# A change to a kernel

A Trainium2 kernel in Tile. Each change is traced through the code before it is run; then its result is given, and at the end why.

## The inputs

From the reference program:

~~~python
D_MODEL = 1024
BATCH = 1
SEQ = 2048
DEPTH = 1
CHUNK = 64
A_HEADS = 4
A_HEAD_DIM = 64
A_WIDTH = A_HEADS * A_HEAD_DIM
SGU_BLOCK = 128
B_WIDTH = 256
CONV_WIDTH = 31
C_HEADS = 8
C_HEAD_DIM = 64
C_WIDTH = C_HEADS * C_HEAD_DIM
DECAY_LORA = 64
ICLR_LORA = 64
MIX_WIDTH = A_WIDTH + B_WIDTH + C_WIDTH
PLE_DIM = 256
C_SHIFT_COLS = 3 * C_WIDTH + DECAY_LORA + ICLR_LORA
IN_COLS = 3 * A_WIDTH + 3 * B_WIDTH + C_SHIFT_COLS + C_WIDTH
RMS_EPS = 1e-6
LN_EPS = 1e-5
GN_EPS = 64e-5
DECAY_SCALE = math.exp(-0.5)
kernel_name = "hybrid_sgu_conformer_rwkv7_stream"
_drawn_inputs = setup_inputs
def setup_inputs(seed: int = 0) -> dict:
    key = jax.random.key(seed)
    ks = jax.random.split(key, 40)
    f32 = jnp.float32
    def nrm(k, shape, scale):
        return jax.random.normal(k, shape, f32) * scale
    def gain(k, shape):
        return 1.0 + 0.05 * jax.random.normal(k, shape, f32)
    L = DEPTH
    return {
        'x': nrm(ks[0], (BATCH, SEQ, D_MODEL), 1.0),
        'p': nrm(ks[1], (DEPTH, BATCH, SEQ, PLE_DIM), 1.0),
        'pre_norm_g': gain(ks[2], (L, D_MODEL)),
        'w_in': nrm(ks[3], (L, D_MODEL, IN_COLS), D_MODEL ** -0.5),
        'sgu_ln_g': gain(ks[4], (L, A_WIDTH)),
        'sgu_ln_b': nrm(ks[5], (L, A_WIDTH), 0.01),
        'sgu_w': nrm(ks[6], (L, A_HEADS, SGU_BLOCK, SGU_BLOCK), SGU_BLOCK ** -0.5),
        'sgu_b': 1.0 + nrm(ks[7], (L, A_HEADS, SGU_BLOCK), 0.1),
        'conv_w': nrm(ks[8], (L, CONV_WIDTH, B_WIDTH), CONV_WIDTH ** -0.5),
        'conv_b': nrm(ks[9], (L, B_WIDTH), 0.01),
        'conv_ln_g': gain(ks[10], (L, B_WIDTH)),
        'conv_ln_b': nrm(ks[11], (L, B_WIDTH), 0.01),
        'pw_w': nrm(ks[12], (L, B_WIDTH, B_WIDTH), B_WIDTH ** -0.5),
        'pw_b': nrm(ks[13], (L, B_WIDTH), 0.01),
        'shift_mu': jax.random.uniform(ks[14], (L, C_SHIFT_COLS), f32),
        'w0': nrm(ks[15], (L, C_WIDTH), 0.5),
        'w_up': nrm(ks[16], (L, DECAY_LORA, C_WIDTH), 0.5 * DECAY_LORA ** -0.5),
        'a0': nrm(ks[17], (L, C_WIDTH), 0.5),
        'a_up': nrm(ks[18], (L, ICLR_LORA, C_WIDTH), 0.5 * ICLR_LORA ** -0.5),
        'k_k': 0.85 + nrm(ks[19], (L, C_WIDTH), 0.05),
        'k_a': gain(ks[20], (L, C_WIDTH)),
        'r_k': nrm(ks[21], (L, C_HEADS, C_HEAD_DIM), 0.1),
        'lnx_g': gain(ks[22], (L, C_WIDTH)),
        'lnx_b': nrm(ks[23], (L, C_WIDTH), 0.01),
        'w_out': nrm(ks[24], (L, MIX_WIDTH, D_MODEL), MIX_WIDTH ** -0.5),
        'post_norm_g': gain(ks[25], (L, D_MODEL)),
        'ple_w': nrm(ks[26], (L, PLE_DIM, D_MODEL), PLE_DIM ** -0.5),
        'ple_gate_w': nrm(ks[27], (L, D_MODEL, D_MODEL), D_MODEL ** -0.5),
        'ple_gate_b': nrm(ks[28], (L, D_MODEL), 0.01),
    }
def setup_inputs(seed=0):
    import zlib
    import numpy as np
    out = dict(_drawn_inputs(seed))
    spreads = {}
    factors = {'sgu_ln_g': 4.287,
     'sgu_ln_b': 46.773,
     'conv_b': 8.0,
     'conv_ln_g': 4.609,
     'conv_ln_b': 59.558,
     'pw_b': 40.9,
     'k_k': 64.0,
     'lnx_b': 30.131,
     'ple_gate_b': 43.271,
     'sgu_b': 4.385,
     'w_up': 4.712,
     'k_a': 5.031,
     'lnx_g': 6.005}
    for name, (base, spread) in spreads.items():
        noise = np.random.default_rng([zlib.crc32(name.encode()), seed]).standard_normal(out[name].shape)
        drawn = base * np.exp(spread * noise) if base else spread * noise
        out[name] = __import__('jax').numpy.asarray(drawn.astype(out[name].dtype))
    for name, factor in factors.items():
        out[name] = (out[name] * factor).astype(out[name].dtype)
    return out
~~~

## The kernel

This version passes the check below. Parts that the changes do not touch are left out, as marked.

~~~python
import heapq
import math
from collections import defaultdict, deque
from contextlib import ExitStack
import concourse.bass as bass
import concourse.tile as tile
from concourse import mybir
from concourse.masks import make_identity
from concourse._compat import with_exitstack
F32 = mybir.dt.float32
F32R = mybir.dt.float32r
AF = mybir.ActivationFunctionType
ALU = mybir.AluOpType
AX = mybir.AxisListType
T = 2048
D = 1024
HT = 1024
DECAY = math.exp(-0.5)
RMS_EPS = 1e-6
LN_EPS = 1e-5
GN_EPS = 64e-5
V_PRE, V_MU, V_W0, V_A0, V_KK, V_KA, V_RK, V_LG, V_LB = 0, 8, 21, 25, 29, 33, 37, 41, 45
V_CB, V_CG, V_CBB, V_PB, V_SG, V_CW = 49, 51, 53, 55, 57, 59
V_N = 59 + 62
BUFS = {"L": 11, "mk": 7, "inv": 5, "w": 6, "jk": 1, "pg": 1, "yc": 2, "yn": 1, "h": 2}
@with_exitstack
def hybrid_kernel(ctx, tc, x, w_in, vecs, wup, pw_w, sgu_wt, sgu_lnb, sgu_b,
                  w_out, post_g, p_t, ple_w, gate_w, gate_b, out):
    nc = tc.nc
    sb = ctx.enter_context(tc.tile_pool(name="sb", bufs=1))
    psp = ctx.enter_context(tc.tile_pool(name="ps", bufs=1, space=bass.MemoryType.PSUM))
    dr = ctx.enter_context(tc.tile_pool(name="dr", bufs=1, space=bass.MemoryType.DRAM))
    ab_s = dr.tile([4, 128, T], F32, name="ab_s")
    ar_s = dr.tile([32, 128, 4, 128], F32, name="ar_s")
    bk_s = dr.tile([32, 128, 4, 2, 64], F32, name="bk_s")
    v_s = dr.tile([T, 2, 4, 64], F32, name="v_s")
    bo_s = dr.tile([4, 128, T], F32, name="bo_s")
    sg_s = dr.tile([4, 128, T], F32, name="sg_s")
    mx_s = dr.tile([T, D], F32, name="mx_s")
    uid = [0]
    def nm(s):
        uid[0] += 1
        return f"{s}{uid[0]}"
    def new(tag, shape=(128, 1024), dt=F32):
        return sb.tile(list(shape), dt, tag=tag, bufs=BUFS[tag], name=nm(tag))
    def at(v):
        tc.cur_priority = int(v * 1000)
    def run(streams):
        heap = []
        for i, g in enumerate(streams):
            heapq.heappush(heap, (next(g), i, g))
        while heap:
            t, i, g = heapq.heappop(heap)
            at(t)
            try:
                heapq.heappush(heap, (next(g), i, g))
            except StopIteration:
                pass
    def zps():
        return psp.tile([128, 1024], F32, tag="z", bufs=2, name=nm("z"))
    def mps(shape=(128, 512), tag="m"):
        return psp.tile(list(shape), F32, tag=tag, bufs=2, name=nm(tag))
    ident = sb.tile([128, 128], F32, name="ident")
    make_identity(nc, ident)
    ones64 = sb.tile([128, 128], F32R, name="ones64")
    onesm = sb.tile([128, 128], F32R, name="onesm")
    mask = sb.tile([128, 128], F32, name="mask")
# ... lines 68 to 73 left out
    for lo in (0, 64):
# ... lines 75 to 83 left out
    tinit = sb.tile([128, 16, 32], F32, name="tinit")
    pick = new("inv", (128, 16, 32))
    nc.gpsimd.memset(tinit, 0.0)
    for dup in range(2):
# ... lines 88 to 93 left out
        else:
            sel = sb.tile([128, 1], F32, name="sel")
# ... lines 96 to 108 left out
    vc = sb.tile([128, V_N], F32, name="vc")
    nc.scalar.copy(vc, vps)
    om = sb.tile([128, 17], F32, name="om")
# ... lines 112 to 115 left out
    def col(i):
        return vc[:, i:i + 1]
    epsr = sb.tile([128, 3], F32, name="epsr")
# ... lines 119 to 121 left out
    warm = sb.tile([128, 1], F32, name="warm")
    nc.scalar.activation(warm, epsr[:, 0:1], AF.Sqrt)
    one1 = sb.tile([1, 64], F32, name="one1")
# ... lines 125 to 149 left out
    zl = sb.tile([128, 13], F32, name="zl")
    halo = sb.tile([128, 2, 30], F32, name="halo")
    nc.gpsimd.memset(halo, 0.0)
    pc = sb.tile([128, 32, 4], F32, name="pc")
    def rstd(dst, src, scale, eps_col, n):
        nc.scalar.activation(dst, src, AF.Sqrt, scale=scale, bias=epsr[:, eps_col:eps_col + 1])
        nc.vector.reciprocal(dst, dst)
    def norm_h(g):
        ssq = sb.tile([128, 4], F32, tag="ssq", bufs=2, name=nm("ssq"))
# ... lines 159 to 165 left out
        rs = sb.tile([128, 4], F32, tag="rs", bufs=2, name=nm("rs"))
# ... lines 167 to 170 left out
    def parts(src):
        hl = [new("mk", dt=F32R) for _ in range(2)]
        nc.scalar.copy(hl[0], src)
        nc.gpsimd.tensor_tensor(out=hl[1], in0=src, in1=hl[0], op=ALU.subtract)
        return hl
    def sums(ps, ones, hls, sl):
        n = 0
        for hl in hls:
            for t in hl:
                nc.tensor.matmul(ps, lhsT=ones, rhs=t[:, sl], start=(n == 0), stop=(n == 2 * len(hls) - 1))
                n += 1
    def recip(t):
        for g in range(4):
            nc.vector.reciprocal(t[:, g * 256:(g + 1) * 256], t[:, g * 256:(g + 1) * 256])
    def build_h(xt):
        h = new("h", (128, 2, 8, 512), F32R)
        for k in range(8):
            tp = mps()
            for i in range(4):
                nc.tensor.transpose(tp[:, i * 128:(i + 1) * 128], xt[i][:, k * 128:(k + 1) * 128], ident)
            nc.scalar.activation(h[:, 0, k, :], tp, AF.Identity, scale=col(V_PRE + k))
            nc.vector.scalar_tensor_tensor(out=h[:, 1, k, :], in0=tp, scalar=col(V_PRE + k),
                                           in1=h[:, 0, k, :], op0=ALU.mult, op1=ALU.subtract)
        return h
    def load_w(ct):
        wr = new("w")
        nc.sync.dma_start(out=wr, in_=w_in[ct])
        ws = [new("w", dt=F32R) for _ in range(2)]
        nc.scalar.copy(ws[0], wr)
        nc.gpsimd.tensor_tensor(out=ws[1], in0=wr, in1=ws[0], op=ALU.subtract)
        return ws
    def gemm1(z, ws, h, g):
        n = 0
        for k in range(8):
            for a, b in ((0, 0), (0, 1), (1, 0)):
                nc.tensor.matmul(z[:, g * 512:(g + 1) * 512], lhsT=ws[a][:, k * 128:(k + 1) * 128],
                                 rhs=h[:, b, k, :], start=(n == 0), stop=(n == 23))
                n += 1
                yield 0.216
    def gemm(z, ws, h, g):
        for _ in gemm1(z, ws, h, g):
            pass
    def shift(j, half, z, tag="L"):
        o = new(tag)
        nc.scalar.activation(o, z, AF.Identity, scale=om[:, j:j + 1])
        nc.vector.scalar_tensor_tensor(out=o[:, 1:], in0=z[:, :HT - 1], scalar=col(V_MU + j), in1=o[:, 1:],
                                       op0=ALU.mult, op1=ALU.add)
        if half == 1:
            nc.vector.scalar_tensor_tensor(out=o[:, 0:1], in0=zl[:, j:j + 1], scalar=col(V_MU + j),
                                           in1=o[:, 0:1], op0=ALU.mult, op1=ALU.add)
        else:
            nc.scalar.copy(zl[:, j:j + 1], z[:, HT - 1:HT])
        return o
    def ch(t):
        return t.rearrange("p (c s) -> p c s", s=64)
    ORDER = [2, 3, 8, 6, 9, 7, 24]
# ... lines 227 to 230 left out
    NG = len(ORDER)
    NT = 6
    TG = {ct: i for i, ct in enumerate(ORDER)}
    W, Z, H, X = {}, {}, {}, {}
    def s_weights():
        for half in range(2):
            for n, ct in enumerate(ORDER):
                if half == 0 or n < NG - NT + 2:
                    yield half * NG + (n - 2.5 if half or n > 1 else n * 0.1 - 0.95)
                    W[half, ct] = load_w(ct)
    def s_x():
        for half in range(2):
            for g in range(2):
                yield half * (NG - 3.5) + 0.1 * g - 1
                X[2 * half + g] = norm_h(2 * half + g)
# ... lines 246 to 265 left out
    def s_lora(half, st):
        b0 = half * NG
        yield b0 + TG[24] + 0.1
        zz = Z[half, 24]
        at(b0 + TG[24] - 5)
        o = shift(12, half, zz, "mk")
        wa = new("pg")
        nc.scalar.activation(wa[0:64, :], o[0:64, :], AF.Tanh)
        nc.vector.tensor_copy(out=wa[64:128, :], in_=o[64:128, :])
        st["wa"] = wa
# ... lines 276 to 296 left out
    def s_prep(half, p, st):
# ... lines 298 to 304 left out
        for g in range(2):
# ... lines 306 to 311 left out
            nc.tensor.matmul(lp, lhsT=wup_t[64:128, p * 128:(p + 1) * 128],
                             rhs=wa[64:128, g * 512:(g + 1) * 512], start=True, stop=True)
            nc.scalar.activation(ic[:, g * 512:(g + 1) * 512], lp, AF.Sigmoid, bias=col(V_A0 + p))
        ep = new("L", (128, 16, 65))
        nc.vector.tensor_tensor_scan(ep.rearrange("p c s -> p (c s)"), rst.rearrange("p c s -> p (c s)"),
                                     sw.rearrange("p c s -> p (c s)"), 0.0, ALU.mult, ALU.add)
        em = new("L")
        nc.scalar.activation(ch(em), ep[:, :, 1:65], AF.Exp, scale=DECAY)
        nc.scalar.activation(ep, ep, AF.Exp, scale=-DECAY)
        nc.scalar.copy(pc[:, 16 * half:16 * half + 16, p], ep[:, :, 64])
        yield b0 + TG[12 + p] + 0.1
        at(b0 + TG[12 + p] - 5)
# ... lines 324 to 331 left out
        for g in range(2):
            sp = mps()
            sums(sp, ones64, [hl], slice(g * 512, (g + 1) * 512))
            nc.vector.tensor_scalar(out=rn[:, g * 512:(g + 1) * 512], in0=sp, scalar1=1e-12, scalar2=None,
                                    op0=ALU.max)
        nc.scalar.activation(rn, rn, AF.Sqrt)
# ... lines 338 to 344 left out
        for g in range(2):
            ar = new("L", (128, 8, 128))
            c8 = slice(8 * g, 8 * g + 8)
            nc.vector.scalar_tensor_tensor(out=ar[:, :, 0:64], in0=ch(rn)[:, c8], scalar=-1.0,
                                           in1=ep[:, c8, 0:64], op0=ALU.mult, op1=ALU.mult)
            nc.vector.tensor_tensor(out=ar[:, :, 64:128], in0=ch(rs_)[:, c8], in1=ep[:, c8, 1:65], op=ALU.mult)
            c0 = 16 * half + 8 * g
            nc.sync.dma_start(out=ar_s[c0:c0 + 8, :, p, :].rearrange("c p s -> p c s"), in_=ar)
        nc.gpsimd.tensor_tensor(out=rn, in0=rn, in1=ic, op=ALU.mult)
        nc.scalar.activation(ic, ic, AF.Identity, scale=col(V_KA + p), bias=om[:, 13 + p:14 + p])
# ... lines 355 to 358 left out
        for par in range(2):
            lo = 64 * par
            dst = bk_s[16 * half:16 * half + 16, lo:lo + 64, p, :, :].rearrange("c p k s -> p k c s")
            nc.sync.dma_start(out=dst[:, par], in_=ch(rn)[lo:lo + 64])
            nc.sync.dma_start(out=dst[:, 1 - par], in_=ch(em)[lo:lo + 64])
        vt = new("L")
        for g in range(2):
            tp = mps()
            for i in range(4):
                nc.tensor.transpose(tp[:, i * 128:(i + 1) * 128],
                                    vs_[:, g * 512 + i * 128:g * 512 + (i + 1) * 128], ident)
            nc.scalar.copy(vt[:, g * 512:(g + 1) * 512], tp)
        for par in range(2):
            nc.sync.dma_start(
                out=v_s[t0:t0 + HT, par, p, :].rearrange("(i t) d -> t i d", t=128),
                in_=vt.rearrange("t (i e d) -> t i e d", e=2, d=64)[:, :, par, :])
# ... lines 375 to 378 left out
        for g in range(2):
            sp = mps()
            sl = slice(g * 512, (g + 1) * 512)
            sums(sp, ones64, [hl], sl)
            nc.vector.tensor_tensor(out=vs_[:, sl], in0=sp, in1=vs_[:, sl], op=ALU.mult)
        nc.sync.dma_start(out=bo_s[p, :, t0:t0 + HT], in_=vs_)
    def silu_c(half, p):
        sg = new("pg")
        nc.scalar.activation(sg, Z[half, 25 + p], AF.Silu)
        nc.sync.dma_start(out=sg_s[p, :, half * HT:half * HT + HT], in_=sg)
    def s_silu(half):
        for p in range(4):
            b = half * NG + TG[25 + p]
            yield b + 0.1
            at(b - 5)
            silu_c(half, p)
    def s_sgu(half, st):
# ... lines 396 to 398 left out
        for ct in range(2):
            yield b0 + TG[2 + ct] + 0.1
            at(b0 + TG[2 + ct] - 5)
            o = new("mk")
            nc.scalar.copy(o, Z[half, 2 + ct])
            va.append(o)
        yield b0 + TG[3] + 0.5
        vn = [new("mk", (128, 4, 256)) for _ in range(2)]
        mv = sb.tile([128, 8, 2], F32, tag="mv", bufs=2, name=nm("mv"))
        for b2 in range(4):
            tp = mps((128, 2, 256))
            for i in range(2):
                for ct in range(2):
                    b = 2 * b2 + i
                    nc.tensor.transpose(tp[:, i, ct * 128:(ct + 1) * 128], va[ct][:, b * 128:(b + 1) * 128], ident)
            rs2 = sb.tile([128, 2], F32, tag="rs2", bufs=2, name=nm("rs2"))
            for i in range(2):
                bst = sb.tile([128, 6], F32, tag="st", bufs=4, name=nm("st"))
# ... lines 417 to 423 left out
        for ct in range(2):
            yield b0 + TG[4 + ct] + 0.1
            at(b0 + TG[4 + ct] - 5)
            ga = new("mk")
            nc.scalar.activation(ga, Z[half, 4 + ct], AF.Silu)
            yield b0 + TG[ct] + 0.1
            at(b0 + TG[ct] - 5)
            nc.vector.tensor_tensor(out=ga, in0=Z[half, ct], in1=ga, op=ALU.mult)
            yield b0 + TG[ct] + 0.5
            oa = new("mk")
            for g in range(2):
                mp = mps((128, 4, 128))
                for b in range(4):
                    for e in range(2):
                        hd = 2 * ct + e
                        nc.tensor.matmul(mp[64 * e:64 * e + 64, b, :],
                                         lhsT=vn[g][:, b, hd * 64:hd * 64 + 64], rhs=swt[:, hd, :],
                                         start=True, stop=True)
                og = oa.rearrange("p (g b t) -> p g b t", g=2, t=128)[:, g]
                nc.vector.scalar_tensor_tensor(out=og, in0=mp, scalar=col(V_SG + ct),
                                               in1=cmat[:, ct, :].unsqueeze(1).to_broadcast([128, 4, 128]),
                                               op0=ALU.mult, op1=ALU.add)
            nc.vector.tensor_tensor(out=oa, in0=oa, in1=ga, op=ALU.mult)
            nc.sync.dma_start(out=ab_s[ct, :, t0:t0 + HT], in_=oa)
    def s_pw(half, st):
        b0 = half * NG
# ... lines 450 to 453 left out
        for g in range(2):
            sl = slice(g * 512, (g + 1) * 512)
            mp = mps()
            sums(mp, onesm, hls, sl)
            for ct in range(2):
# ... lines 459 to 461 left out
        for ct in range(2):
            sq = new("mk")
            nc.scalar.activation(sq, cv[ct], AF.Square)
            hls.append(parts(sq))
        rb = new("mk")
        for g in range(2):
            sl = slice(g * 512, (g + 1) * 512)
            vp = mps()
            sums(vp, onesm, hls, sl)
            nc.scalar.activation(rb[:, sl], vp, AF.Sqrt, bias=epsr[:, 1:2])
# ... lines 472 to 483 left out
    def pw_in(half, ct, st):
        st["gb", ct] = gb = new("pg")
        nc.scalar.activation(gb, Z[half, 10 + ct], AF.Silu)
    def pw_out(half, ct, st):
        gb = st["gb", ct]
        for g in range(2):
            sl = slice(g * 512, (g + 1) * 512)
            pp = mps()
            for k in range(2):
                nc.tensor.matmul(pp, lhsT=pw_t[:, k, ct * 128:(ct + 1) * 128], rhs=st["cv", k][:, sl],
                                 start=(k == 0), stop=(k == 1))
                yield 0.86
            nc.vector.scalar_tensor_tensor(out=gb[:, sl], in0=pp, scalar=col(V_PB + ct), in1=gb[:, sl],
                                           op0=ALU.add, op1=ALU.mult)
        nc.sync.dma_start(out=ab_s[2 + ct, :, half * HT:half * HT + HT], in_=gb)
    S = []
    S += [s_weights(), s_x(), s_gemm(), s_silu(0), s_const()]
# ... lines 501 to 505 left out
    def split(dst_hi, dst_lo, src):
        nc.scalar.copy(dst_hi, src)
        nc.vector.tensor_tensor(out=dst_lo, in0=src, in1=dst_hi, op=ALU.subtract)
    run(S)
    P2 = 2 * NG - NT
    wo = []
    def load_wo(k):
        if k % 4 == 0:
            wo.append(new("h", (128, 2, 4, 1024), F32R))
        wr = new("w")
        nc.sync.dma_start(out=wr, in_=w_out[k * 128:(k + 1) * 128, :])
        nc.scalar.copy(wo[-1][:, 0, k % 4, :], wr)
        nc.gpsimd.tensor_tensor(out=wo[-1][:, 1, k % 4, :], in0=wr, in1=wo[-1][:, 0, k % 4, :], op=ALU.subtract)
    def tail():
        cts = ORDER[NG - NT:]
        for n, ct in enumerate(cts[:-2]):
            z = Z[1, ct] = zps()
            for g in range(2):
                yield from gemm1(z, W[1, ct], H[2 + g], g)
            if ct < 12:
                pw_in(1, ct - 10, st)
                yield from pw_out(1, ct - 10, st)
            else:
                silu_c(1, ct - 25)
            if n + 2 < NT:
                W[1, cts[n + 2]] = load_w(cts[n + 2])
        for ct in cts[-2:]:
            Z[1, ct] = zps()
        for g in range(2):
            for ct in cts[-2:]:
                yield from gemm1(Z[1, ct], W[1, ct], H[2 + g], g)
                if g == 1:
                    silu_c(1, ct - 25)
            for k in range(4):
                load_wo(4 * g + k)
        pg.append(new("pg"))
        nc.sync.dma_start(out=pg[0], in_=post_g.partition_broadcast(128))
    fq = deque()
    now = [0]
# ... lines 545 to 558 left out
    def fill(budget):
        at(P2 + 0.4 * now[0])
        mix(forced.pop(now[0], []), budget)
        now[0] += 1
    def pad(t):
        f = now[0]
        while fq and t > 0 and fq[0][0] <= f:
            try:
                c = next(fq[0][1])
                t -= c
                yield c
            except StopIteration:
                fq.popleft()
    def wait(t):
        yield from pad(t)
    def hot():
        at(P2 + 0.4 * now[0] - 8)
    def load_chunk(u, s, i):
        if i == 0:
            u.update({"ar": [], "bt": [], "bk": [], "uv": [], "mk": []})
        c = 4 * s + i
        arbt = new("L", (128, 2, 4, 128))
        nc.sync.dma_start(out=arbt[:, 0], in_=ar_s[c])
        if i % 2 == 0:
            u["bk2"] = new("L", (128, 2, 4, 128))
        bk = u["bk2"][:, i % 2]
        nc.sync.dma_start(out=bk, in_=bk_s[c].rearrange("p q k s -> p q (k s)"))
        u["ar"].append(arbt[:, 0])
        u["bt"].append(arbt[:, 1])
        u["bk"].append(bk)
    def load_v(u, s, j):
        c = 4 * s + 2 * j
        uv2 = new("L", (128, 2, 2, 256))
        for par in range(2):
            lo = 64 * par
            nc.gpsimd.memset(uv2[lo:lo + 64, :, par, :], 0.0)
            lo = 64 - lo
            for k in range(2):
                nc.sync.dma_start(out=uv2[lo:lo + 64, k, par, :],
                                  in_=v_s[(c + k) * 64:(c + k + 1) * 64, par].rearrange("t q d -> t (q d)"))
        u["uv"] += [uv2[:, 0], uv2[:, 1]]
    def scores(u, i):
        if i == 0:
            u["e1"] = new("inv", (128, 2, 16, 32))
        gd = u["e1"][:, 0]
        ar, bk, bt = u["ar"][i], u["bk"][i], u["bt"][i]
        mk = new("mk", (128, 2, 4, 128))
        u["mk"].append(mk)
        sp = [mps((128, 4, 128)) for _ in range(2)]
        for par in range(2):
            lo = 64 * par
            for p in range(4):
                nc.tensor.matmul(sp[par][:, p, :], lhsT=bk[lo:lo + 64, p, :], rhs=ar[lo:lo + 64, p, :],
                                 start=True, stop=True)
                yield 0.27
        for par in range(2):
            nc.vector.tensor_tensor(out=mk[:, par], in0=sp[par],
                                    in1=mask.unsqueeze(1).to_broadcast([128, 4, 128]), op=ALU.mult)
        for q in range(4):
            par, s0 = q // 2, 32 * (q % 2)
            nc.scalar.copy(gd[32 * q:32 * q + 32, 4 * i:4 * i + 4, :], mk[32 * q:32 * q + 32, par, :, s0:s0 + 32])
        tp = mps((128, 4, 128))
        for p in range(4):
            nc.tensor.transpose(tp[:, p, :], bk[:, p, :], ident)
            yield 0.22
        nc.scalar.copy(bt, tp)
    def inverse(u):
        gd, tmp2 = u["e1"][:, 0], u["e1"][:, 1]
        ml = new("inv", (128, 32, 32))
        nc.vector.transpose(out=ml.rearrange("l t s -> l (t s)"),
                            in_=gd.rearrange("p c t -> p t c").unsqueeze(2).to_broadcast([128, 32, 2, 16]))
        tl = gd
        nc.vector.tensor_copy(out=tl, in_=tinit)
        u["tt"] = tt = new("inv", (128, 16, 64))
        for q in (1, 3):
            nc.gpsimd.memset(tt[32 * q:32 * q + 32, :, 0:32], 0.0)
        for m in range(31, 0, -1):
            j0 = m // 2
            nj = 16 - j0
            tmp = tmp2
            nc.vector.tensor_tensor(out=tmp[:, :nj, :m], in0=tl[:, j0:, m:m + 1].to_broadcast([128, nj, m]),
                                    in1=ml[:, m, :m].unsqueeze(1).to_broadcast([128, nj, m]), op=ALU.mult)
            nc.vector.tensor_tensor(out=tl[:, j0:, :m], in0=tl[:, j0:, :m], in1=tmp[:, :nj, :m], op=ALU.add)
        tdn = new("inv", (128, 2, 16, 32))
        u["td"], u["tn"] = td, tn = tdn[:, 0], tdn[:, 1]
        nc.vector.transpose(out=td.rearrange("p c (j d) -> p j d c", d=2), in_=tl.rearrange("l j s -> l (j s)"))
        nc.vector.transpose(out=tn.rearrange("p c t -> p (c t)"), in_=td.rearrange("p c t -> p (c t)"))
        for q in range(4):
            s0 = 32 * (q % 2)
            nc.scalar.copy(tt[32 * q:32 * q + 32, :, s0:s0 + 32], td[32 * q:32 * q + 32])
    def below1(u):
        zp = mps((128, 16, 32))
        for cp in range(16):
            for par in range(2):
                lo = 64 * par
                nc.tensor.matmul(zp[lo + 32:lo + 64, cp, :], lhsT=u["mk"][cp // 4][lo:lo + 32, par, cp % 4, 32:64],
                                 rhs=u["tn"][lo:lo + 32, cp, :], start=True, stop=True, tile_position=(lo, lo + 32))
        u["zs"] = zs = u["e1"][:, 1]
        for par in range(2):
            lo = 64 * par + 32
            nc.scalar.copy(zs[lo:lo + 32], zp[lo:lo + 32])
        yield 1.1
    def below2(u):
        zs, td, tt = u["zs"], u["td"], u["tt"]
        tp = mps((128, 16, 32))
        for cp in range(16):
            for par in range(2):
                lo = 64 * par
                nc.tensor.matmul(tp[lo:lo + 32, cp, :], lhsT=zs[lo + 32:lo + 64, cp, :],
                                 rhs=td[lo + 32:lo + 64, cp, :], start=True, stop=True, tile_position=(lo + 32, lo))
        for par in range(2):
            lo = 64 * par
            nc.scalar.copy(tt[lo:lo + 32, :, 32:64], tp[lo:lo + 32])
        yield 1.1
    def chain(s, u, i, state, yc):
        c = 4 * s + i
        ar, uv, mk, bt = u["ar"][i], u["uv"][i], u["mk"][i], u["bt"][i]
        hot()
        ru = mps((128, 2, 256), tag="c")
        rp, up = ru[:, 0], ru[:, 1]
        for p in range(4):
            for par in range(2):
                lo = 64 * par
                o = rp[lo:lo + 64, p * 64:(p + 1) * 64]
                nc.tensor.matmul(o, lhsT=mk[:, par, p, 0:64], rhs=uv[:, par, p * 64:(p + 1) * 64],
                                 start=True, stop=False)
                nc.tensor.matmul(o, lhsT=ar[lo:lo + 64, p, 0:64], rhs=state[lo:lo + 64, p * 64:(p + 1) * 64],
                                 start=False, stop=True)
        rc = sb.tile([128, 256], F32, tag="rc", bufs=2, name=nm("rc"))
        nc.vector.tensor_copy(out=rc, in_=rp)
        fill(BUD)
        hot()
        tt = u["tt"]
        for p in range(4):
            for par in range(2):
                lo = 64 * par
                nc.tensor.matmul(up[lo:lo + 64, p * 64:(p + 1) * 64], lhsT=tt[lo:lo + 64, 4 * i + p, :],
                                 rhs=rc[lo:lo + 64, p * 64:(p + 1) * 64], start=True, stop=True)
        nc.vector.tensor_copy(out=uv[0:64, 0, :], in_=up[0:64, :])
        nc.scalar.copy(uv[64:128, 1, :], up[64:128, :])
        fill(BUD)
        hot()
        sy = mps((128, 2, 4, 64), tag="c")
        sp, yp = sy[:, 0].rearrange("p q d -> p (q d)"), sy[:, 1]
        for p in range(4):
            for par in range(2):
                lo = 64 * par
                nc.tensor.matmul(sp[lo:lo + 64, p * 64:(p + 1) * 64], lhsT=bt[:, p, lo:lo + 64],
                                 rhs=uv[:, par, p * 64:(p + 1) * 64], start=True, stop=True)
        st2 = sb.tile([128, 256], F32, tag="st2", bufs=3, name=nm("st2"))
        nc.vector.tensor_tensor(out=st2, in0=sp, in1=state, op=ALU.add)
        nc.vector.tensor_tensor(out=st2.rearrange("p (q d) -> p q d", d=64),
                                in0=st2.rearrange("p (q d) -> p q d", d=64),
                                in1=pc[:, c, :].unsqueeze(2).to_broadcast([128, 4, 64]), op=ALU.mult)
        fill(BUD)
        hot()
        for p in range(4):
            for par in range(2):
                lo = 64 * par
                o = yp[lo:lo + 64, p, :]
                nc.tensor.matmul(o, lhsT=state[lo:lo + 64, p * 64:(p + 1) * 64], rhs=ar[lo:lo + 64, p, 64:128],
                                 start=True, stop=False)
                nc.tensor.matmul(o, lhsT=uv[:, par, p * 64:(p + 1) * 64], rhs=mk[:, par, p, 64:128],
                                 start=False, stop=True)
        nc.scalar.copy(yc[:, :, 64 * (i % 2):64 * (i % 2) + 64], yp)
        return st2
    F = {}
    def norm1(t, yc):
        yn = new("yn", (128, 512))
        yk = mps()
        for p in range(4):
            nc.tensor.transpose(yk[:, p * 128:(p + 1) * 128], yc[:, p, :], ident)
        yield 0.43
        yv = yk.rearrange("t (h d) -> t h d", d=64)
        gmv = sb.tile([128, 8, 2], F32, tag="gmv", bufs=2, name=nm("gmv"))
        for h in range(8):
            st = sb.tile([128, 6], F32, tag="st", bufs=4, name=nm("st"))
            nc.vector.bn_stats(out=st, in_=yv[:, h, :])
            nc.vector.bn_aggr(out=gmv[:, h, :], in_=st)
        grs = sb.tile([128, 8], F32, tag="grs", bufs=2, name=nm("grs"))
        rstd(grs, gmv[:, :, 1], 1.0, 2, 8)
        yh = yn.rearrange("t (h d) -> t h d", d=64)
        nc.vector.tensor_tensor(out=yh, in0=yv, in1=gmv[:, :, 0:1].to_broadcast([128, 8, 64]), op=ALU.subtract)
        nc.gpsimd.tensor_tensor(out=yh, in0=yh, in1=grs.unsqueeze(2).to_broadcast([128, 8, 64]), op=ALU.mult)
        tsl = slice(t * 128, (t + 1) * 128)
        bs = new("w", (128, 2, 4, 128))
        nc.sync.dma_start(out=bs[:, 0], in_=bo_s[:, :, tsl].rearrange("q p t -> p q t"))
        nc.sync.dma_start(out=bs[:, 1], in_=sg_s[:, :, tsl].rearrange("q p t -> p q t"))
        oc = new("w", (128, 8, 128))
        nc.sync.dma_start(out=oc[:, 0:4, :], in_=ab_s[:, :, tsl].rearrange("q p t -> p q t"))
        F[t] = (yn, bs, oc)
    def norm2(t):
        yn, bs, oc = F[t]
        yt = mps((128, 4, 128))
        for p in range(4):
            nc.tensor.transpose(yt[:, p, :], yn[:, p * 128:(p + 1) * 128], ident)
        yield 0.43
        for p in range(4):
            nc.scalar.activation(oc[:, 4 + p, :], yt[:, p, :], AF.Identity, scale=col(V_LG + p),
                                 bias=col(V_LB + p))
        nc.gpsimd.tensor_tensor(out=oc[:, 4:8, :], in0=oc[:, 4:8, :], in1=bs[:, 0], op=ALU.add)
        nc.gpsimd.tensor_tensor(out=oc[:, 4:8, :], in0=oc[:, 4:8, :], in1=bs[:, 1], op=ALU.mult)
        oT = [new("w", (128, 8, 128), F32R) for _ in range(2)]
        nc.scalar.copy(oT[0], oc)
        nc.gpsimd.tensor_tensor(out=oT[1], in0=oc, in1=oT[0], op=ALU.subtract)
        F[t] = oT
    def outgemm(t):
# ... lines 766 to 768 left out
        for k in range(8):
            for nh in range(2):
                for n, (a, b) in enumerate(((0, 0), (0, 1), (1, 0))):
                    nc.tensor.matmul(mx[:, nh * 512:(nh + 1) * 512], lhsT=oT[a][:, k, :],
                                     rhs=wo[k // 4][:, b, k % 4, nh * 512:(nh + 1) * 512],
                                     start=(k == 0 and n == 0), stop=(k == 7 and n == 2))
                    yield 0.216
        jk = new("jk")
        sq = sb.tile([128, 1], F32, tag="sq1", bufs=2, name=nm("sq"))
        nc.scalar.activation(jk, mx, AF.Square, accum_out=sq)
        rstd(sq, sq, 1.0 / D, 0, 1)
        nc.vector.scalar_tensor_tensor(out=jk, in0=mx, scalar=sq, in1=pg[0], op0=ALU.mult, op1=ALU.mult)
        nc.sync.dma_start(out=mx_s[tsl, :], in_=jk)
    gw, gbt = {}, []
    def load_gate(k):
        if k == 10:
            gbb = new("L")
            nc.sync.dma_start(out=gbb, in_=gate_b.partition_broadcast(128))
            gbt.append(gbb)
            return
        if k == 4:
            gw["h"] = new("h", (128, 2, 4, 1024), F32R)
        if 4 <= k < 8:
            hl = [gw["h"][:, j, k - 4, :] for j in range(2)]
        else:
            hl = [new("mk" if k == 8 or k == 9 and j == 0 else "L", dt=F32R) for j in range(2)]
        wr = new("w")
        src = gate_w[k * 128:(k + 1) * 128, :] if k < 8 else ple_w[(k - 8) * 128:(k - 7) * 128, :]
        nc.sync.dma_start(out=wr, in_=src)
        split(hl[0], hl[1], wr)
        gw[k] = hl
    G = {}
    def gate_in(i):
        tsl = slice(i * 128, (i + 1) * 128)
        x2 = new("inv")
        nc.sync.dma_start(out=x2, in_=mx_s[tsl, :])
        xi = new("inv")
        nc.sync.dma_start(out=xi, in_=x[tsl, :])
        nc.vector.tensor_tensor(out=x2, in0=x2, in1=xi, op=ALU.add)
        pt = new("yn", (128, 2, 128))
        nc.sync.dma_start(out=pt, in_=p_t.rearrange("(k p) t -> p k t", p=128)[:, :, tsl])
        pT = new("yc", (128, 2, 2, 128), F32R)
        split(pT[:, 0], pT[:, 1], pt)
        xT = [new("w", (128, 8, 128), F32R) for _ in range(2)]
        G[i] = (x2, pT, xT)
    def gate_tr(i):
        x2, pT, xT = G[i]
        for b in range(2):
            tp = mps((128, 4, 128))
            for k in range(4):
                nc.tensor.transpose(tp[:, k, :], x2[:, (4 * b + k) * 128:(4 * b + k + 1) * 128], ident)
            nc.scalar.copy(xT[0][:, 4 * b:4 * b + 4, :], tp)
            nc.vector.tensor_tensor(out=xT[1][:, 4 * b:4 * b + 4, :], in0=tp,
                                    in1=xT[0][:, 4 * b:4 * b + 4, :], op=ALU.subtract)
    def gate_mm(i):
# ... lines 824 to 827 left out
        ot = new("inv")
        blocks = (range(4), range(4, 8)) if i == 0 else (range(8),)
        pps = []
        def pp_mm(nh):
            pp = mps(tag="c")
            pps.append(pp)
            n = 0
            for k in range(2):
                for a, b in ((0, 0), (0, 1), (1, 0)):
                    nc.tensor.matmul(pp, lhsT=pT[:, a, k, :], rhs=gw[8 + k][b][:, nh * 512:(nh + 1) * 512],
                                     start=(n == 0), stop=(n == 5))
                    n += 1
                    yield 0.216
        for ks in blocks:
            last = ks[-1] == 7
            for nh in range(2):
# ... lines 844 to 846 left out
                for k in ks:
                    for n, (a, b) in enumerate(((0, 0), (0, 1), (1, 0))):
                        nc.tensor.matmul(gz[:, sl], lhsT=xT[a][:, k, :], rhs=gw[k][b][:, sl],
                                         start=(k == 0 and n == 0), stop=(k == 7 and n == 2))
                        yield 0.216
                if not last:
                    continue
                nc.vector.tensor_tensor(out=ot[:, sl], in0=gz[:, sl], in1=gbb[:, sl], op=ALU.add)
                nc.scalar.activation(ot[:, sl], ot[:, sl], AF.Sigmoid)
                nc.vector.tensor_tensor(out=ot[:, sl], in0=pps[nh], in1=ot[:, sl], op=ALU.mult)
                nc.vector.tensor_tensor(out=ot[:, sl], in0=ot[:, sl], in1=x2[:, sl], op=ALU.add)
            if not last:
                yield None
        nc.sync.dma_start(out=out[tsl, :], in_=ot)
    NS = 8
    BUD = 1.8
    MIX = 0.7
    U = [{} for _ in range(NS + 1)]
    def call(fn, *a):
        def g():
            fn(*a)
            return
            yield
        return g()
    pg = []
    with tc.manual_schedule(engines={mybir.EngineType.PE}):
        at(P2)
        state = sb.tile([128, 256], F32, tag="st2", bufs=3, name="state0")
        nc.gpsimd.memset(state, 0.0)
        for i in range(4):
            load_chunk(U[0], 0, i)
        for j in range(2):
            load_v(U[0], 0, j)
        for i in range(2):
            load_chunk(U[1], 1, i)
        tl = tail()
        fq.append((0, tl))
        def go(t, *gens):
            at(P2)
            mix(gens, t)
        go(6)
        for i in range(4):
            go(1.0, scores(U[0], i))
        inverse(U[0])
        go(25)
        go(1.3, below1(U[0]))
        go(1.3, below2(U[0]))
        for i in range(2):
            go(1.3, scores(U[1], i))
        load_chunk(U[1], 1, 2)
        for s in range(NS):
# ... lines 898 to 909 left out
                forced[f + 12].append(call(load_v, un, s + 1, 1))
            if s + 2 < NS:
                un = U[s + 2]
                forced[f + 8].append(call(load_chunk, un, s + 2, 0))
                forced[f + 8].append(call(load_chunk, un, s + 2, 1))
                forced[f + 10].append(scores(un, 0))
                forced[f + 11].append(scores(un, 1))
                forced[f + 11].append(call(load_chunk, un, s + 2, 2))
            if s == NS - 1:
                for n, k in enumerate((8, 9, 10, 0, 1, 2, 3)):
                    forced[f + n].append(call(load_gate, k))
                forced[f + 9].append(call(gate_in, 0))
                forced[f + 10].append(call(gate_tr, 0))
            for i in range(4):
                if i % 2 == 0:
                    yc = new("yc", (128, 4, 128))
                state = chain(s, U[s], i, state, yc)
                if i % 2 == 1:
                    t = 2 * s + i // 2
                    f = now[0]
                    forced[f].append(norm1(t, yc))
                    forced[f + 2].append(norm2(t))
                    fq.append((f + 5, outgemm(t)))
            U[s].clear()
        P3 = P2 + 0.4 * now[0]
        gates = [gate_mm(0)]
        def upto(g):
            for c in g:
                if c is None:
                    return
        fill(BUD)
        while fq and fq[0][0] <= now[0] + 3:
# ... lines 942 to 950 left out
        for i in range(16):
            at(P3 + 1.4 * i)
            g = gates[0] if i == 0 else gate_mm(i)
            for n, _ in enumerate(g):
                if n == 2 and i < 15:
                    gate_in(i + 1)
                if n == (18 if i == 0 else 36) and i < 15:
                    gate_tr(i + 1)
_TC = dict(schedule_with_timeline_sim=True)
_NAMES = ["x", "w_in", "vecs", "wup", "pw_w", "sgu_wt", "sgu_lnb", "sgu_b",
          "w_out", "post_g", "p_t", "ple_w", "gate_w", "gate_b"]
def _layout(i):
    import numpy as np
    def c(a):
        return np.ascontiguousarray(a)
    def rows(a):
        return np.reshape(a, (-1, 128))
    vecs = np.concatenate(
        [rows(i[n]) for n in ("pre_norm_g", "shift_mu", "w0", "a0", "k_k", "k_a", "r_k", "lnx_g", "lnx_b",
                              "conv_b", "conv_ln_g", "conv_ln_b", "pw_b", "sgu_ln_g", "conv_w")], 0)
    return {
        "x": c(i["x"][0]),
        "w_in": c(i["w_in"][0].reshape(8, 128, 29, 128).transpose(2, 1, 0, 3).reshape(29, 128, 1024)),
# ... lines 974 to 986 left out
def kernel(**inputs):
# ... lines 988 to 990 left out
    laid = _layout({k: _np.asarray(v) for k, v in inputs.items()})
    nc = _bacc.Bacc("TRN2", target_bir_lowering=False, num_devices=1)
    arrays, args = {}, []
    for name in _NAMES:
        a = laid[name]
        arrays[f"in_{name}_dram"] = a
        args.append(nc.dram_tensor(f"in_{name}_dram", a.shape, mybir.dt.from_np(a.dtype), kind="ExternalInput").ap())
    args.append(nc.dram_tensor("out_0_dram", (T, D), F32, kind="ExternalOutput").ap())
    with tile.TileContext(nc, **_TC) as tc:
        hybrid_kernel(tc, *args)
    r = _run(nc, [arrays], core_ids=[0])
    return r.results[0]["out_0_dram"].reshape(1, T, D)
~~~

## The check

Each version is built for the chip and then run in the instruction-level simulator with its race detector on. The run must end, and the outputs must be finite and agree with the reference within bounds. A version can fail by a data race, a semaphore race, a deadlock, NaN or inf, wrong values, a read of memory that it has not written, or a refusal by the build. The simulator fills memory that was never written with NaN and refuses most reads of bytes that still belong to an earlier tile. Tile gives a tile its slot at its first write; tiles of one tag take their slots in the order in which the code first writes them, while other ready work may be reordered; a deadlock over slots is found when the kernel is built. The race detector takes semaphore waits and drains, with what follows from them, as order. Queue order serves between TensorE's matmuls and transposes, except in the row-tile case below; on another engine it does not order a compute instruction's write after an earlier compute instruction's read, whatever the distance. It also counts as data races, when nothing orders them, two engines on one PSUM bank and 32-partition quadrant, reads included; two matmuls from different row tiles of one tiling mode into one bank and quadrant; and two Pool instructions in which different Q7 cores both read or both write the same 16 partitions, the cores being counted from each operand's start partition. A wait on an engine's compute instruction covers its earlier compute instructions. Most reads of SBUF or PSUM bytes last written under another tensor's name are refused, padding included.

## Change 1, to the kernel above

~~~diff
--- before.py
+++ after.py
@@ -575,24 +575,23 @@
         at(P2 + 0.4 * now[0] - 8)
     def load_chunk(u, s, i):
         if i == 0:
-            u.update({"ar": [], "bt": [], "bk": [], "uv": [], "mk": []})
+            u.update({"am": [], "mk": [], "bt": [], "bk": [], "uv": []})
         c = 4 * s + i
-        arbt = new("L", (128, 2, 4, 128))
-        nc.sync.dma_start(out=arbt[:, 0], in_=ar_s[c])
+        am = new("L", (128, 2, 4, 128))
+        for par in range(2):
+            lo = 64 * par
+            nc.sync.dma_start(out=am[lo:lo + 64, par], in_=ar_s[c, lo:lo + 64])
         if i % 2 == 0:
             u["bk2"] = new("L", (128, 2, 4, 128))
         bk = u["bk2"][:, i % 2]
         nc.sync.dma_start(out=bk, in_=bk_s[c].rearrange("p q k s -> p q (k s)"))
-        u["ar"].append(arbt[:, 0])
-        u["bt"].append(arbt[:, 1])
+        u["am"].append(am)
         u["bk"].append(bk)
     def load_v(u, s, j):
         c = 4 * s + 2 * j
         uv2 = new("L", (128, 2, 2, 256))
         for par in range(2):
-            lo = 64 * par
-            nc.gpsimd.memset(uv2[lo:lo + 64, :, par, :], 0.0)
-            lo = 64 - lo
+            lo = 64 - 64 * par
             for k in range(2):
                 nc.sync.dma_start(out=uv2[lo:lo + 64, k, par, :],
                                   in_=v_s[(c + k) * 64:(c + k + 1) * 64, par].rearrange("t q d -> t (q d)"))
@@ -601,22 +600,27 @@
         if i == 0:
             u["e1"] = new("inv", (128, 2, 16, 32))
         gd = u["e1"][:, 0]
-        ar, bk, bt = u["ar"][i], u["bk"][i], u["bt"][i]
-        mk = new("mk", (128, 2, 4, 128))
+        am, bk = u["am"][i], u["bk"][i]
+        mb = new("mk", (128, 2, 4, 128))
+        mk, bt = mb[:, 0], mb[:, 1]
         u["mk"].append(mk)
+        u["bt"].append(bt)
         sp = [mps((128, 4, 128)) for _ in range(2)]
         for par in range(2):
             lo = 64 * par
             for p in range(4):
-                nc.tensor.matmul(sp[par][:, p, :], lhsT=bk[lo:lo + 64, p, :], rhs=ar[lo:lo + 64, p, :],
+                nc.tensor.matmul(sp[par][:, p, :], lhsT=bk[lo:lo + 64, p, :], rhs=am[lo:lo + 64, par, p, :],
                                  start=True, stop=True)
                 yield 0.27
         for par in range(2):
-            nc.vector.tensor_tensor(out=mk[:, par], in0=sp[par],
-                                    in1=mask.unsqueeze(1).to_broadcast([128, 4, 128]), op=ALU.mult)
+            lo, hi = 64 * par, 64 - 64 * par
+            nc.scalar.copy(mk[lo:lo + 64], sp[par][lo:lo + 64])
+            nc.vector.tensor_tensor(out=am[hi:hi + 64, par], in0=sp[par][hi:hi + 64],
+                                    in1=mask[hi:hi + 64].unsqueeze(1).to_broadcast([64, 4, 128]), op=ALU.mult)
+        nc.gpsimd.tensor_tensor(out=mk, in0=mk, in1=mask.unsqueeze(1).to_broadcast([128, 4, 128]), op=ALU.mult)
         for q in range(4):
-            par, s0 = q // 2, 32 * (q % 2)
-            nc.scalar.copy(gd[32 * q:32 * q + 32, 4 * i:4 * i + 4, :], mk[32 * q:32 * q + 32, par, :, s0:s0 + 32])
+            s0 = 32 * (q % 2)
+            nc.scalar.copy(gd[32 * q:32 * q + 32, 4 * i:4 * i + 4, :], mk[32 * q:32 * q + 32, :, s0:s0 + 32])
         tp = mps((128, 4, 128))
         for p in range(4):
             nc.tensor.transpose(tp[:, p, :], bk[:, p, :], ident)
@@ -651,7 +655,7 @@
         for cp in range(16):
             for par in range(2):
                 lo = 64 * par
-                nc.tensor.matmul(zp[lo + 32:lo + 64, cp, :], lhsT=u["mk"][cp // 4][lo:lo + 32, par, cp % 4, 32:64],
+                nc.tensor.matmul(zp[lo + 32:lo + 64, cp, :], lhsT=u["mk"][cp // 4][lo:lo + 32, cp % 4, 32:64],
                                  rhs=u["tn"][lo:lo + 32, cp, :], start=True, stop=True, tile_position=(lo, lo + 32))
         u["zs"] = zs = u["e1"][:, 1]
         for par in range(2):
@@ -672,23 +676,24 @@
         yield 1.1
     def chain(s, u, i, state, yc):
         c = 4 * s + i
-        ar, uv, mk, bt = u["ar"][i], u["uv"][i], u["mk"][i], u["bt"][i]
+        am, uv, mk, bt = u["am"][i], u["uv"][i], u["mk"][i], u["bt"][i]
         hot()
-        ru = mps((128, 2, 256), tag="c")
-        rp, up = ru[:, 0], ru[:, 1]
-        for p in range(4):
-            for par in range(2):
-                lo = 64 * par
-                o = rp[lo:lo + 64, p * 64:(p + 1) * 64]
-                nc.tensor.matmul(o, lhsT=mk[:, par, p, 0:64], rhs=uv[:, par, p * 64:(p + 1) * 64],
-                                 start=True, stop=False)
-                nc.tensor.matmul(o, lhsT=ar[lo:lo + 64, p, 0:64], rhs=state[lo:lo + 64, p * 64:(p + 1) * 64],
-                                 start=False, stop=True)
+        ry = mps((128, 2, 256), tag="c")
+        for par in range(2):
+            for p in range(4):
+                nc.tensor.matmul(ry[:, par, p * 64:(p + 1) * 64], lhsT=am[:, par, p, :],
+                                 rhs=uv[:, par, p * 64:(p + 1) * 64], start=True, stop=True)
         rc = sb.tile([128, 256], F32, tag="rc", bufs=2, name=nm("rc"))
-        nc.vector.tensor_copy(out=rc, in_=rp)
+        nc.vector.tensor_copy(out=rc[0:64], in_=ry[0:64, 0])
+        nc.scalar.copy(rc[64:128], ry[0:64, 1])
+        lo = 64 * (i % 2)
+        yr = yc[lo:lo + 64].rearrange("t (q e d) -> t e q d", e=2, d=64)
+        nc.scalar.copy(yr, ry[64:128].rearrange("t e (q d) -> t e q d", d=64))
         fill(BUD)
         hot()
         tt = u["tt"]
+        us = mps((128, 2, 256), tag="c")
+        up, sp = us[:, 0], us[:, 1]
         for p in range(4):
             for par in range(2):
                 lo = 64 * par
@@ -698,38 +703,38 @@
         nc.scalar.copy(uv[64:128, 1, :], up[64:128, :])
         fill(BUD)
         hot()
-        sy = mps((128, 2, 4, 64), tag="c")
-        sp, yp = sy[:, 0].rearrange("p q d -> p (q d)"), sy[:, 1]
-        for p in range(4):
+        y2 = mps((128, 4, 64), tag="c")
+        for par in range(2):
+            lo = 64 * par
+            for p in range(4):
+                nc.tensor.matmul(sp[lo:lo + 64, p * 64:(p + 1) * 64], lhsT=bt[:, p, lo:lo + 64],
+                                 rhs=uv[:, par, p * 64:(p + 1) * 64], start=True, stop=True)
+            for p in range(4):
+                nc.tensor.matmul(y2[lo:lo + 64, p, :], lhsT=mk[lo:lo + 64, p, 64:128],
+                                 rhs=uv[lo:lo + 64, par, p * 64:(p + 1) * 64], start=True, stop=True)
+        if c < 31:
+            nx = U[s + (i + 1) // 4]["uv"][(i + 1) % 4]
+            st1 = sb.tile([128, 256], F32, tag="st1", bufs=1, name=nm("st1"))
+            nc.vector.tensor_tensor(out=st1, in0=sp, in1=state, op=ALU.add)
             for par in range(2):
                 lo = 64 * par
-                nc.tensor.matmul(sp[lo:lo + 64, p * 64:(p + 1) * 64], lhsT=bt[:, p, lo:lo + 64],
-                                 rhs=uv[:, par, p * 64:(p + 1) * 64], start=True, stop=True)
-        st2 = sb.tile([128, 256], F32, tag="st2", bufs=3, name=nm("st2"))
-        nc.vector.tensor_tensor(out=st2, in0=sp, in1=state, op=ALU.add)
-        nc.vector.tensor_tensor(out=st2.rearrange("p (q d) -> p q d", d=64),
-                                in0=st2.rearrange("p (q d) -> p q d", d=64),
-                                in1=pc[:, c, :].unsqueeze(2).to_broadcast([128, 4, 64]), op=ALU.mult)
+                (nc.vector if par == 0 else nc.gpsimd).tensor_tensor(
+                    out=nx[lo:lo + 64, par].rearrange("p (q d) -> p q d", d=64),
+                    in0=st1[lo:lo + 64].rearrange("p (q d) -> p q d", d=64),
+                    in1=pc[lo:lo + 64, c, :].unsqueeze(2).to_broadcast([64, 4, 64]), op=ALU.mult)
+            st2 = sb.tile([128, 256], F32, tag="st2", bufs=2, name=nm("st2"))
+            nc.vector.tensor_tensor(out=st2.rearrange("p (q d) -> p q d", d=64),
+                                    in0=st1.rearrange("p (q d) -> p q d", d=64),
+                                    in1=pc[:, c, :].unsqueeze(2).to_broadcast([128, 4, 64]), op=ALU.mult)
+            state = st2
+        for par in range(2):
+            nc.vector.tensor_tensor(out=yr[:, par], in0=y2[64 * par:64 * par + 64], in1=yr[:, par], op=ALU.add)
         fill(BUD)
-        hot()
-        for p in range(4):
-            for par in range(2):
-                lo = 64 * par
-                o = yp[lo:lo + 64, p, :]
-                nc.tensor.matmul(o, lhsT=state[lo:lo + 64, p * 64:(p + 1) * 64], rhs=ar[lo:lo + 64, p, 64:128],
-                                 start=True, stop=False)
-                nc.tensor.matmul(o, lhsT=uv[:, par, p * 64:(p + 1) * 64], rhs=mk[:, par, p, 64:128],
-                                 start=False, stop=True)
-        nc.scalar.copy(yc[:, :, 64 * (i % 2):64 * (i % 2) + 64], yp)
-        return st2
+        return state
     F = {}
     def norm1(t, yc):
         yn = new("yn", (128, 512))
-        yk = mps()
-        for p in range(4):
-            nc.tensor.transpose(yk[:, p * 128:(p + 1) * 128], yc[:, p, :], ident)
-        yield 0.43
-        yv = yk.rearrange("t (h d) -> t h d", d=64)
+        yv = yc.rearrange("t (h d) -> t h d", d=64)
         gmv = sb.tile([128, 8, 2], F32, tag="gmv", bufs=2, name=nm("gmv"))
         for h in range(8):
             st = sb.tile([128, 6], F32, tag="st", bufs=4, name=nm("st"))
@@ -747,6 +752,7 @@
         oc = new("w", (128, 8, 128))
         nc.sync.dma_start(out=oc[:, 0:4, :], in_=ab_s[:, :, tsl].rearrange("q p t -> p q t"))
         F[t] = (yn, bs, oc)
+        return ()
     def norm2(t):
         yn, bs, oc = F[t]
         yt = mps((128, 4, 128))
@@ -871,12 +877,14 @@
     pg = []
     with tc.manual_schedule(engines={mybir.EngineType.PE}):
         at(P2)
-        state = sb.tile([128, 256], F32, tag="st2", bufs=3, name="state0")
+        state = sb.tile([128, 256], F32, tag="st2", bufs=2, name="state0")
         nc.gpsimd.memset(state, 0.0)
         for i in range(4):
             load_chunk(U[0], 0, i)
         for j in range(2):
             load_v(U[0], 0, j)
+        for par in range(2):
+            nc.gpsimd.memset(U[0]["uv"][0][64 * par:64 * par + 64, par], 0.0)
         for i in range(2):
             load_chunk(U[1], 1, i)
         tl = tail()
@@ -922,7 +930,7 @@
                 forced[f + 10].append(call(gate_tr, 0))
             for i in range(4):
                 if i % 2 == 0:
-                    yc = new("yc", (128, 4, 128))
+                    yc = new("yc", (128, 512))
                 state = chain(s, U[s], i, state, yc)
                 if i % 2 == 1:
                     t = 2 * s + i // 2
~~~

### Trace

1. Hunks in order.
- `load_chunk`: `am` (tag L, (128,2,4,128)) replaces `arbt`; two DMAs fill `am[lo:lo+64, par]`.
- `load_v`: the memset of `uv2[lo:lo+64,:,par,:]` goes; the DMA half is `64-64*par`.
- `scores`: `mb` (tag mk) holds `mk` and `bt`; ScalarE copies `sp[par][lo:lo+64]`, VectorE writes `am[hi:hi+64, par]`; GpSimd masks `mk`.
- `below1`: the `par` index of `mk` is dropped.
- `chain`, first part: `ry` (tag c, (128,2,256)), `rc` halves, `yr` view of `yc`; `us` (tag c) holds `up`, `sp`.
- `chain`, second part: `y2` (tag c), `nx`, `st1` (bufs 1), `st2` (bufs 2), final add into `yr`.
- `norm1`: the transposes and the `yield` go; `return ()` is added.
- Main block: `state0` bufs 2, memset of `U[0]["uv"][0]`, `yc` becomes (128,512).

2. Is all of `am` written before `chain` reads `am[:, par, p, :]`? For par=0 the DMA fills partitions 0-63 and `scores` writes 64-127; for par=1 the DMA fills 64-127 and `scores` writes 0-63. The score matmuls read only `am[lo:lo+64, par]`, the DMA half. Both halves are covered.

3. Is all of `uv` written? `load_v` fills par=0 at 64-127 and par=1 at 0-63. The other halves come from the new memset for c=0 and from `nx[lo:lo+64, par]` for c=1..31. With s=0, i=0 the target is `U[0]["uv"][1]`; i=3 gives `U[1]["uv"][0]`; c=30 gives `U[7]["uv"][3]`; c=31 skips the block. Whether `load_v(un, s+1, 0)` is traced before chain i=3 is set in lines left out (`mix` also partly left out).

4. Values of the first product. `bk` carries b in columns 0:64 for par=0 and in 64:128 for par=1, so `sp[par][lo:lo+64]` is the b rows and `sp[par][hi:hi+64]` the k rows. `am[:, par, p, :]` contracted with `uv` (state at lo, v at hi) gives a·state plus masked k·v in rows 0-63 and r·state plus masked k·v in rows 64-127. `y2` adds the b·u term. `yr` is indexed t, (q e d), which equals the old transposed layout. The u copies overwrite the state half after `ry` has read it, a hazard that Tile tracks across engines. The arithmetic agrees with the old chain.

5. Does `scores` put two engines on one bank and quadrant? `sp[par]` is (128,4,128) fp32, 2048 bytes, one bank. For par=0 ScalarE reads quadrants 0-1 and VectorE reads quadrants 2-3; par=1 swaps them. The quadrants are disjoint. The VectorE inputs `sp[par][hi:]` and `mask[hi:]` start on the same partition, one in PSUM, one in SBUF.

6. The same question for `ry`: 2×256×4 = 2048 bytes, one bank. `nc.vector.tensor_copy(out=rc[0:64], in_=ry[0:64, 0])` reads quadrants 0-1, columns 0-255. `nc.scalar.copy(rc[64:128], ry[0:64, 1])` reads quadrants 0-1, columns 256-511. The Trainium skill, "PSUM — Partial Sum Buffer", states that a ScalarE read and a VectorE read collide on one bank and quadrant even at disjoint columns. Both reads go through the one tile `ry`, and Tile's bank tracker serializes same-bank pairs of two different engines within a tensor. That wait orders them. The third read, `ry[64:128]`, is ScalarE on quadrants 2-3. The eight matmuls all span 128 rows with start and stop set, so no accumulation group stays open.

7. Row tiles in `y2`. `y2 = mps((128, 4, 64), tag="c")` takes one bank. For par=0, `y2[0:64, p]` has `lhsT=mk[0:64, ...]`: row tile 0, quadrants 0-1. For par=1 the row tile is 64 and the quadrants are 2-3. Different row tiles meet in the bank but never in a quadrant.

8. Row tiles in `us`. `up` writes: par=0 row tile 0 into quadrants 0-1, par=1 row tile 64 into quadrants 2-3, K=64. `sp` writes: `lhsT=bt[:, p, lo:lo+64]`, K=128, another tiling mode, into the same bank. These also read `uv[:, par]`, which waits on the copy out of `up[lo:lo+64]`, which waits on the `up` matmuls of that quadrant pair. The par=0 `sp` matmuls write quadrants 0-1 while ScalarE may read `up[64:128]`, quadrants 2-3: disjoint, and within one tensor in any case.

9. Slots of tag c, bufs 2, three tiles per chunk. Chunk 0: `ry` slot 0, `us` slot 1, `y2` slot 0. Chunk 1: `ry` slot 1, `us` slot 0, `y2` slot 1. `y2` needs `ry` released; its readers depend only on the `ry` matmuls and on `rc`/`yc` slots. The next `ry` needs `us` released, after `st1 = sp + state`. The next `us` needs `y2` released, after the adds into `yr`. Each release depends on TensorE work earlier in queue order, so no cycle arises. At c=31 `sp` is written and never read, which is harmless.

10. `st2` with bufs 2: `state0` slot 0, chunk 0 writes slot 1, chunk 1 needs slot 0, whose last reader is `st1` of chunk 0. `st1` (bufs 1) is released after its three readers. SBUF goes from 3×1024 to 2×1024 + 1024 bytes; `yc` stays 2048 bytes. The L and mk tiles keep 4096 bytes and the count per chunk, and both are last read in the same chunk's chain.

11. Pool instructions. The memsets write `uv[0:64, 0]` and `uv[64:128, 1]`: different partitions. The GpSimd `nx` write starts at 64 for all three operands. Counted from the start partition, core 0 handles partitions 64-79 of `st1`, `pc` and `nx`. Does another Pool instruction touch these with a different core? `st1` and `pc` are otherwise read by VectorE in the printed lines; `nx` bytes are no longer memset. Successive `nx` instructions use the same start. `mask` is read by GpSimd from partition 0 in every `scores`; its set-up is left out.

12. `norm1` no longer contains `yield`, so `forced[f].append(norm1(t, yc))` runs the body at once, directly after the chain for odd i, and stores `()`. `yc` is complete by then: rows 0-63 from even i, rows 64-127 from odd i. How `mix` consumes an entry is left out; the printed `pad` uses `next`, which a tuple would refuse in Python, but `pad` works on `fq`, not `forced`. The `w` tiles `bs` and `oc` are now taken slightly earlier in trace order, for t=0 at fill count 6. The weights of `tail` share tag w, bufs 6; the relative order depends on `mix`.

13. Operand legality. `nc.scalar.copy(rc[64:128], ry[0:64, 1])` and the `yr` copy for even i shift by 64 partitions; each operand has its own start address, and the Trainium skill does not say ScalarE must match them. The final add has `in0=y2[64*par:...]` in PSUM and `in1=yr[:, par]` in SBUF; the Trainium skill, "VectorE: DVE Perf Modes", states the start-partition refusal for SBUF inputs, and only one input is in SBUF. GpSimd touches no PSUM.

14. Weighing. No fault is certain in the printed lines. The riskiest new access is the pair of reads of `ry[0:64, 0]` and `ry[0:64, 1]` by two engines in one bank and quadrant; `ry = mps((128, 2, 256), tag="c")` keeps them in one tensor, where Tile orders them. The remaining risks are the tuple handed to `mix`, a slot cycle on w or L from the earlier `norm1` and `nx` writes, and the partition-shifted operands. The forecast is a pass, with moderate confidence.

Verdict before the run: it passes the check (chance of passing: 57 in 100).

### Result

The version passed the check.

## Why change 1 passed

A near version failed with a data race:

~~~text
PsumBankConflict: PSUM bank conflict (core 0): PE WRITE(c697_5355) and the earlier PE WRITE(c697_5355) both use PSUM bank 6, partitions 0-31, and nothing orders them: the earlier instruction is PE instruction #3303 and engine PE is only synchronized with PE instructions through #3281. PSUM collision: two Tensor Engine matmuls from different row tiles (stationary operands at SBUF partitions 0 and 64, tiling mode 64x64) write the same PSUM bank quadrant (partitions 0-63 and 0-63) without ordering. The PE array runs different row tiles of one tiling mode concurrently; on trn2 this is NRT error 1004 (PSUM_COLLISION) at 4 or more fp32 columns per matmul and silently wrong sums at 1-2 columns.
[cut]
~~~

From that version to this one:

~~~diff
--- before.py
+++ after.py
@@ -704,5 +704,5 @@
         fill(BUD)
         hot()
-        y2 = mps((128, 2, 4, 64), tag="c")[64 * (i % 2):64 * (i % 2) + 64]
+        y2 = mps((128, 4, 64), tag="c")
         for par in range(2):
             lo = 64 * par
@@ -711,5 +711,5 @@
                                  rhs=uv[:, par, p * 64:(p + 1) * 64], start=True, stop=True)
             for p in range(4):
-                nc.tensor.matmul(y2[:, par, p, :], lhsT=mk[lo:lo + 64, p, 64:128],
+                nc.tensor.matmul(y2[lo:lo + 64, p, :], lhsT=mk[lo:lo + 64, p, 64:128],
                                  rhs=uv[lo:lo + 64, par, p * 64:(p + 1) * 64], start=True, stop=True)
         if c < 31:
@@ -728,5 +728,6 @@
                                     in1=pc[:, c, :].unsqueeze(2).to_broadcast([128, 4, 64]), op=ALU.mult)
             state = st2
-        nc.vector.tensor_tensor(out=yr, in0=y2, in1=yr, op=ALU.add)
+        for par in range(2):
+            nc.vector.tensor_tensor(out=yr[:, par], in0=y2[64 * par:64 * par + 64], in1=yr[:, par], op=ALU.add)
         fill(BUD)
         return state
~~~

The most exposed place is the new `y2` product in `chain`. Its stationary operand `mk[lo:lo + 64, p, 64:128]` starts at partition 0 for par=0 and at 64 for par=1, so two row tiles of one tiling mode write the single bank of `y2 = mps((128, 4, 64), tag="c")`. The rule is stated in the check and repeated in the message: matmuls from different row tiles of one tiling mode must not write one bank and quadrant unordered, and TensorE queue order does not order them. The output `y2[lo:lo + 64, p, :]` keeps it right: par=0 lands in partitions 0-63, par=1 in 64-127.

The near version cut `y2` to `[64 * (i % 2):64 * (i % 2) + 64]` and wrote `y2[:, par, p, :]`, so for even i both row tiles hit partitions 0-63. Its message names that: stationary operands at partitions 0 and 64, mode 64x64, partitions 0-63 twice. It gives no variable name, so `c697_5355` is likely `y2`. The loop of two adds into `yr[:, par]` follows the new layout.

The Trainium skill, "PSUM — Partial Sum Buffer", measures the collision per bank and quadrant, as the message does, but also quotes AWS that different row tiles cannot access one bank at once. The passing layout shares a bank; its behaviour on the chip is not run.

The trace in hindsight. Step 7 decided it: "Different row tiles meet in the bank but never in a quadrant", the property that the near version lacked. Step 14 ranked the `ry` reads as riskiest instead. The simulator pass settles the three doubts of step 14: `mix` accepts the `()` from `norm1`, no slot cycle forms on w or L, and the partition-shifted operands build. It also settles the order of `load_v` in step 3. Steps 3, 11 and 12 rested on left-out lines, as did the mask contents in step 4 and the count "at fill count 6"; step 13 rested on a guess.

To carry over. When a change adds matmuls of one tiling mode whose `lhsT` starts at partition 0 in one trip and 64 in another and both write one PSUM bank with nothing ordering them, check that their output partitions fall in different quadrants; different columns of the same partitions in that bank do not separate them.
